# A change to a kernel

A Trainium2 kernel in raw Bass. Each change is traced through the code before it is run; then its result is given, and at the end why.

## The inputs

From the reference program:

~~~python
D_MODEL = 1024
BATCH = 1
SEQ = 512
DEPTH = 2
EPS = 1e-6
MLA_HEADS = 4
MLA_NOPE = 128
MLA_ROPE = 64
MLA_V = 128
MLA_Q_RANK = 384
MLA_KV_RANK = 256
MLA_ROPE_BASE = 10000.0
Q_BLOCK = 128
GLA_HEADS = 4
GLA_DK = 32
GLA_DV = 64
GLA_GATE_RANK = 16
GLA_GATE_NORM = 16.0
GLA_CHUNK = 64
RET_HEADS = 4
RET_DK = 32
RET_DV = 64
RET_CHUNK = 64
RET_ROPE_BASE = 10000.0
D_MIX = MLA_HEADS * MLA_V + GLA_HEADS * GLA_DV + RET_HEADS * RET_DV
IN_SIZES = (MLA_Q_RANK, MLA_KV_RANK, MLA_ROPE,
            GLA_HEADS * GLA_DK, GLA_HEADS * GLA_DK, GLA_HEADS * GLA_DV, GLA_GATE_RANK, GLA_HEADS * GLA_DV,
            RET_HEADS * RET_DK, RET_HEADS * RET_DK, RET_HEADS * RET_DV, RET_HEADS * RET_DV)
D_IN = sum(IN_SIZES)
D_FF = 2816
CONV_W = 3
DEPTH_2 = 1
HEAD_DIM = 64
BRANCH_WIDTH = D_MODEL // 2
A_GROUPS = ((128, 1), (512, 4), (2048, 16))
A_HEADS = BRANCH_WIDTH // HEAD_DIM
B_HEADS = BRANCH_WIDTH // HEAD_DIM
B_KV_HEADS = B_HEADS // 4
M_HEADS = 4
N_MEM = 256
def setup_inputs(seed=0):
    out = dict(first_inputs(seed))
    for name, value in second_inputs(seed + 1).items():
        if name != "x":
            out[name + "_2"] = value
    return out
def setup_inputs(seed=0):
    import zlib
    import numpy as np
    out = dict(_drawn_inputs(seed))
    spreads = {}
    factors = {'mla_q_norm': 3.836,
     'gla_b_gate': 8.0,
     'gla_out_norm': 7.28,
     'ret_out_norm': 7.267,
     'ffn_norm': 2.8,
     'ffn_conv_b': 3.773,
     'q_norm_2': 8.0,
     'k_norm_2': 8.0,
     'g_mem_2': 4.842}
    for name, (base, spread) in spreads.items():
        noise = np.random.default_rng([zlib.crc32(name.encode()), seed]).standard_normal(out[name].shape)
        drawn = base * np.exp(spread * noise) if base else spread * noise
        out[name] = __import__('jax').numpy.asarray(drawn.astype(out[name].dtype))
    for name, factor in factors.items():
        out[name] = (out[name] * factor).astype(out[name].dtype)
    return out
~~~

## The kernel

This version passes the check below. Parts that the changes do not touch are left out, as marked.

~~~python
import math
from collections import defaultdict
from contextlib import ExitStack
from functools import partial
import numpy as np
import concourse.bass as bass
from concourse import mybir
F32 = mybir.dt.float32
F32R = mybir.dt.float32r
BF16 = mybir.dt.bfloat16
U8 = mybir.dt.uint8
ALU = mybir.AluOpType
ACT = mybir.ActivationFunctionType
AX = mybir.AxisListType
P = 128
S = 512
# ... lines 17 to 30 left out
HD = 64
# ... lines 32 to 50 left out
def constants():
# ... lines 52 to 91 left out
    rope = np.stack([mc, ms, rc, rs], 1).astype(f)
    late = np.concatenate([sel[0], sel[1], block64, ac, as_], 1).astype(f)
# ... lines 94 to 103 left out
    return dict(c_main=main, c_rope=rope, c_late=late, c_levels=levels, c_win=win, c_arope=a_rope)
def build(nc, A, out, PER):
    ctx = ExitStack()
    sems = {}
    def sem(name):
        if name not in sems:
            sems[name] = ctx.enter_context(nc.semaphore(name))
        return sems[name]
    with ctx:
# ... lines 113 to 119 left out
        ident, swap64, swap32, dup, dup_swap, causal = (cm[:, i * P:(i + 1) * P] for i in range(6))
# ... lines 121 to 133 left out
        rms_a = sb("rms_a", [P, S])
# ... lines 135 to 180 left out
        conv = rms_a
# ... lines 182 to 184 left out
        sq_b = at("sq_b", 80, [P, 5, S])
# ... lines 186 to 188 left out
        late = at("late", 32, [P, 3 * P + 2 * S])
# ... lines 190 to 196 left out
        q_b = at("q_b", 48, [P, 5, S])
# ... lines 198 to 208 left out
        tmp2 = at("tmp2", 92, [P, S])
# ... lines 210 to 216 left out
        ps = ctx.enter_context(nc.psum_tensor("ps", [P, 8, 512], F32))
# ... lines 218 to 221 left out
        def upto(eng, name, k=None):
            k = count[name] if k is None else k
            return layer[eng] * PER.get(name, 0) + CREDIT.get(name, 0) + k
        def tick(name, by=1):
            count[name] += by
            return by
# ... lines 228 to 257 left out
        def second_chunks():
            out = []
            for hp in range(4):
                for gi in range(A_GROUPS):
                    c0 = (gi * A_HEADS + 2 * hp) * HD
# ... lines 263 to 324 left out
        def a_pairs():
            pairs = []
            for hp in range(A_HEADS // 2):
                buf = qk[:, hp % 2]
                for r in range(RES):
# ... lines 330 to 335 left out
                    for e in range(2):
                        vcol = lambda gi: slice((gi * A_HEADS + 2 * hp + e) * HD, (gi * A_HEADS + 2 * hp + e + 1) * HD)
# ... lines 338 to 340 left out
        def b_pairs():
            pairs = []
            for hp in range(B_HEADS // 2):
                j = hp // 2
                for r in range(RES):
                    score = [(0, S, lambda lo, hp=hp, j=j, r=r: (q_b[lo:lo + 64, hp, r * P:r * P + P], k_b[lo:lo + 64, j, :]))]
                    pairs.append(Pair(score, None, [[v_b[:, c, j * HD:j * HD + HD] for c in range(RES)]] * 2))
# ... lines 348 to 372 left out
        def att_pe(pe, groups, probs, probs_t, fill={}, early={}, roped={}):
# ... lines 374 to 378 left out
            def scores(i):
                if i in roped:
                    pe.wait_ge(sem("roped"), upto(pe, "roped", roped[i]))
# ... lines 382 to 441 left out
        def att_dve(dve, groups, fill={}, early={}):
# ... lines 443 to 457 left out
            for i, it in enumerate(insts):
                dve.wait_ge(sem("score"), upto(dve, "score", base + i + 1))
                if it.mask is not None:
# ... lines 461 to 463 left out
                    dve.tensor_tensor(part, part, table, ALU.add).then_inc(sem("masked"), tick("masked"))
# ... lines 465 to 481 left out
        def pair_pe(pe, pairs, bank, ring, probs, probs_t, inv, fill={}, early=None, roped={}):
            base, pbase, hbase = att_base["pe"], att_base["pe_pair"], att_base["pe_pair"] // RES
            def scores(p):
                if p in roped:
                    pe.wait_ge(sem("roped"), upto(pe, "roped", roped[p]))
# ... lines 487 to 542 left out
        def pair_act(act, pairs, bank, pr, pt, norm, fill={}):
# ... lines 544 to 580 left out
        def pair_dve(dve, pairs, bank, inv, norm, fill={}):
            base, hbase = att_base["dve"], att_base["dve_pair"]
            def reduce(p, e):
# ... lines 584 to 587 left out
                if pairs[p].mask is not None:
                    dve.tensor_tensor(part, part, pairs[p].mask, ALU.add).then_inc(sem("masked"), tick("masked"))
# ... lines 590 to 592 left out
            def invert(h):
# ... lines 594 to 598 left out
                dve.tensor_copy(inv[:].rearrange("p (h d) -> p h d", h=8),
                                r.unsqueeze(2).to_broadcast([P, 8, HD])).then_inc(sem("pair_inv"), tick("pair_inv"))
# ... lines 601 to 630 left out
                act.activation(buf[k], t, ACT.Square).then_inc(sem("sq"), tick("sq"))
                act.wait_ge(sem("sq"), upto(act, "sq"))
        def norm_stat(pe, first, tiles, bank, weights=None):
            for i, t in enumerate(tiles):
                pe.wait_ge(sem("sq"), upto(pe, "sq", first + i + 1))
# ... lines 636 to 638 left out
            ins.then_inc(sem("stat"), tick("stat"))
        def sum_stat(pe, k):
            pe.wait_ge(sem("sq_sum"), upto(pe, "sq_sum", k))
            pe.matmul(ps[:, STAT_BANK, :], ones[:, :], rms_a[:], start=True, stop=True).then_inc(sem("stat"), tick("stat"))
        def norm_factor(act, first, bank, dim, dst):
            act.wait_ge(sem("stat"), upto(act, "stat", first + 1))
            n = dst.shape[-1]
            act.activation(dst, ps[:, bank, 0:n], ACT.Ln, bias=eps[:, 0:1], scale=1.0 / dim).then_inc(sem("log_ms"), tick("log_ms"))
            act.wait_ge(sem("log_ms"), upto(act, "log_ms"))
            act.activation(dst, dst, ACT.Exp, scale=-0.5).then_inc(sem("rms"), tick("rms"))
            act.wait_ge(sem("rms"), upto(act, "rms"))
# ... lines 650 to 681 left out
        def features(pe, slot, half, K, hi, lo, bank, cols=P, n=S, k0=0, first=True, last=True, ready=None, order=None):
# ... lines 683 to 701 left out
        def tokens(pe, slot, half, K, hi, lo, bank, tiles=(0, 1), c0=0, n=256, ready=None):
# ... lines 703 to 738 left out
        def _(sp):
# ... lines 740 to 779 left out
            def swap_halves(hp, j, t):
# ... lines 781 to 784 left out
                if n > 3:
                    sp.wait_ge(sem("roped"), upto(sp, "roped", n - 3))
# ... lines 787 to 789 left out
            for c, (K, parts) in enumerate(second):
                if c == C2_V:
                    sp.wait_ge(sem("stat"), upto(sp, "stat", 2))
# ... lines 793 to 795 left out
                if c == C2_MA:
                    sp.wait_ge(sem("pair_pv"), upto(sp, "pair_pv", PAIRS))
                    sp.dma_start(late[:], A["c_late"]).then_inc(sem("late_loaded"), 16)
# ... lines 799 to 862 left out
        def _(pe):
# ... lines 864 to 891 left out
            with pe.Fori(0, DEPTH) as l:
# ... lines 893 to 955 left out
                        pe.wait_ge(sem("log_ms"), upto(pe, "log_ms", 2))
# ... lines 957 to 964 left out
                for t in range(2 * C_UKV, 2 * C_OUT):
                    tile(t, 2, kv_hi, kv_lo, "f" if t < 2 * C_UKV + 4 else "t")
                    if t == 2 * C_UKV + 1:
# ... lines 968 to 970 left out
                        pe.matmul(ps[:, 7, :], dup[0:64, :], kg[0:64, :], start=True, stop=True).then_inc(sem("rot"), tick("rot"))
                        for j in range(2):
                            pe.matmul(ps[:, 5 + j, :], swap64, qr[:, j, :], start=True, stop=True).then_inc(sem("rot"), tick("rot"))
                pe.wait_ge(sem("tile_copied"), upto(pe, "tile_copied", 2 * C_OUT))
                pe.wait_ge(sem("roped"), upto(pe, "roped", 3))
                def ret_halves():
                    for j in range(2):
                        pe.matmul(ps[:, 3 * j, :], swap32, lin[:, 2 + j, :], start=True, stop=True).then_inc(sem("rot"), tick("rot"))
                def ret_pairs(first):
                    if first == 0:
                        pe.wait_ge(sem("roped"), upto(pe, "roped", 5))
# ... lines 982 to 1030 left out
                            j = 3 * q + part
                            split_ready(C_DOWN + 6 * i + j)
                            pe.wait_ge(sem("hid_lo"), upto(pe, "hid_lo", 8 * part + K))
                            for half in range(2):
                                if part == 0:
                                    pe.wait_ge(sem("tile_copied"), upto(pe, "tile_copied", T_DOWN + 4 * i + 2 * q + half - 3))
                                features(pe, j % 2, half, K, hid_hi, hid_lo, 2 * q + half, k0=8 * part,
                                             first=part == 0, last=part == 2).then_inc(sem("tile_done"), tick("tile_done"))
                count["tile_done"] = 2 * CH_LAYER
            end_layer("pe")
            layer[pe] = 2
            att_base.update(pe=0, pe_o=0)
            sum_stat(pe, 0)
            norm_stat(pe, 0, tiles_of(sq_2), 6)
            def tile2(t, kind="f", K=KD, hi=h_hi, lo=h_lo, n=S, ready=None, part=None):
                c, half = t // 2, t % 2
                b = bank2[t]
                if part == 1:
                    features(pe, c % 2, half, K, hi, lo, b, first=False,
                             order=range(K // 2, K)).then_inc(sem("tile_done"), tick("tile_done"))
                    return
                if half == 0:
                    split_ready(c)
                if before2[t] is not None:
                    pe.wait_ge(sem("tile_copied"), upto(pe, "tile_copied", before2[t] + 1))
                if part == 0:
                    features(pe, c % 2, half, K, hi, lo, b, last=False, order=range(K // 2))
                    return
                if kind == "f":
                    ins = features(pe, c % 2, half, K, hi, lo, b, n=n, ready=ready)
                elif kind == "t":
                    ins = tokens(pe, c % 2, half, K, hi, lo, b, (2 * half, 2 * half + 1), ready=ready)
                else:
                    ins = tokens(pe, c % 2, half, K, hi, lo, b, (half,))
                ins.then_inc(sem("tile_done"), tick("tile_done"))
            def chunk2(c, *a, **kw):
                tile2(2 * c, *a, **kw)
                tile2(2 * c + 1, *a, **kw)
            def turn_branch(first):
                for k in range(4):
                    for r in range(RES):
                        ins = pe.transpose(ps[:, 4 + k, r * P:r * P + P], o_br[:, r, k * P:k * P + P], ident)
                    ins.then_inc(sem("o_turned"), tick("o_turned"))
            def merge_tile(c0, k, first, part=None):
                if k % 4 == 2:
                    pe.wait_ge(sem("h_lo"), upto(pe, "h_lo", first + 4))
                if k % 4 < 2:
                    tile2(2 * c0 + k, part=part)
                else:
                    tile2(2 * c0 + k, K=4, hi=gt_hi, lo=gt_lo)
            split_ready(0)
            two_tiles(pe, 0, KD, h_hi, h_lo, bank2[0:2], (P, P), 0)
            chunk2(1)
            chunk2(2)
            for t in range(12):
                tile2(2 * C2_V + t, "t")
            def values_copied():
                pe.wait_ge(sem("tile_copied"), upto(pe, "tile_copied", 2 * C2_V + 12))
            def next_tile(hp, j, part):
                t = 2 * (C2_QK + 3 * hp + 3) + j
                tile2(t, part=part)
            pair_pe(pe, a_pairs(), A_BANKS, 1, prob2, prob2_t, inv_a,
                    fill=slots(*[(SLOT_A[hp][2 * j + part], partial(next_tile, hp, j, part))
                                 for hp in range(4) for j in range(6) for part in range(2)]),
                    early=values_copied, roped={RES * hp: 6 * hp + 6 for hp in range(4)})
            chunk2(C2_GA)
            pe.wait_ge(sem("tile_copied"), upto(pe, "tile_copied", 2 * C2_GA))
            pe.wait_ge(sem("norm_kept"), upto(pe, "norm_kept", RES))
            for t in range(NT):
                ins = pe.transpose(ps[:, T_BANK, t * P:t * P + P], v_feat[:, t * P:t * P + P], ident)
            ins.then_inc(sem("v_turned"), 1)
            def stat_b(j):
# ... lines 1103 to 1130 stand in the diff
                ins = pe.matmul(ps[:, 4 + j, :], late[:, j * P:j * P + P], q_b[:, 4, :], start=True, stop=True)
            ins.then_inc(sem("k_spread"), tick("k_spread"))
            pe.wait_ge(sem("k_b"), upto(pe, "k_b", 2))
            pe.wait_ge(sem("v_kept"), 1)
            pair_pe(pe, b_pairs(), B_BANKS, 2, prob_b, prob_bt, inv_b,
                    fill=slots(*[(i, partial(merge_tile, C2_MA, k, 8, part)) for i, (k, part) in SLOT_B.items()]))
            chunk2(C2_GB)
            pe.wait_ge(sem("mem_loaded"), 16)
            for k in range(KD):
                if k > 3:
                    pe.wait_ge(sem("mem_t"), upto(pe, "mem_t", k - 3))
                for t in range(2):
                    ins = pe.transpose(ps[:, 4 + k % 4, t * P:t * P + P], mem_in[:, t, k * P:k * P + P], ident)
                ins.then_inc(sem("mem_turned"), tick("mem_turned"))
            tile2(2 * C2_GB + 2)
            pe.wait_ge(sem("mem_t"), upto(pe, "mem_t", 8))
            norm_stat(pe, 13, tiles_of(mem_sq), STAT_BANK)
            tile2(2 * C2_GB + 3)
            pe.wait_ge(sem("pair_out"), upto(pe, "pair_out", 2 * RES))
            chunk2(C2_MQ)
            chunk2(C2_MQ + 1)
            pe.wait_ge(sem("h_lo"), upto(pe, "h_lo", 20))
            for j in range(4):
                chunk2(C2_KV + j, "f" if j < 2 else "m", hi=mem_hi, lo=mem_lo, n=N_MEM)
            pe.wait_ge(sem("tile_copied"), upto(pe, "tile_copied", 2 * C2_MB))
            pe.wait_ge(sem("h_lo"), upto(pe, "h_lo", 24))
            att_pe(pe, m_groups(), prob2, prob2_t,
                   fill={i: partial(merge_tile, C2_MB, k, 20) for i, k in FILL_M.items()})
            chunk2(C2_GM)
            pe.wait_ge(sem("o_norm"), upto(pe, "o_norm", RES))
            turn_branch(24)
            chunk2(C2_GM + 1)
            for k in range(16):
                merge_tile(C2_MM, k, 24)
            split_ready(C2_OUT)
            for t in (2 * C2_OUT, 2 * C2_OUT + 1):
                pe.wait_ge(sem("tile_copied"), upto(pe, "tile_copied", before2[t] + 1))
            two_tiles(pe, C2_OUT % 2, KD, h_hi, h_lo, [bank2[2 * C2_OUT + i] for i in range(2)], (P, P), 28)
            for t in range(2 * C2_OUT + 2, 2 * C2_OUT + KD):
                tile2(t)
            sum_stat(pe, KD - 1)
            for r in range(RES):
                pe.wait_ge(sem("out_full"), upto(pe, "out_full", r + 1))
                for q in range(2):
                    if 2 * r + q > 1:
                        pe.wait_ge(sem("out_copied"), upto(pe, "out_copied", 2 * r + q - 1))
                    for k in range(4):
                        ins = pe.transpose(ps[:, 4 + q, k * P:k * P + P], out_t[:, 4 * q + k, r * P:r * P + P], ident)
                    ins.then_inc(sem("out_turned"), tick("out_turned"))
            end_layer("pe")
        @block.scalar
        def _(act):
            def copy_tile(tile, bank, dst, rows=P, func=ACT.Copy, n=S, **kw):
                act.wait_ge(sem("tile_done"), upto(act, "tile_done", tile + 1))
                src = ps[0:rows, bank, 0:n]
                if len(dst.shape) == 3:
                    src = src.rearrange("p (a n) -> p a n", a=dst.shape[1])
                act.activation(dst, src, func, **kw).then_inc(sem("tile_copied"), tick("tile_copied"))
                act.wait_ge(sem("tile_copied"), upto(act, "tile_copied"))
            def high(c, slot, K, loaded):
                n = K * 256
                act.wait_ge(sem(f"w_loaded{slot}"), upto(act, f"w_loaded{slot}", 16 * loaded))
                act.activation(w_hi[:, slot, 0:n], w_raw[:, slot, 0:n], ACT.Copy).then_inc(sem("w_high"), 1)
            act.preload_act_table_set("natural_log_exp_and_others")
            for k in range(KD):
                act.wait_ge(sem("init_turn"), k + 1)
                act.activation(x_t[:, k], ps[:, MAIN + k % 4, :], ACT.Copy).then_inc(sem("init_xt"), 1)
            for l in range(DEPTH):
                act.wait_ge(sem("gains_turned"), l + 1)
                act.activation(gains[:, l], ps[:, l, 0:G_N], ACT.Copy).then_inc(sem("init_gains"), 1)
# ... lines 1201 to 1207 left out
            with act.Fori(0, DEPTH) as l:
# ... lines 1209 to 1213 left out
                norm_factor(act, 0, STAT_BANK, D, rms_a[:])
# ... lines 1215 to 1239 left out
                for t, d in enumerate(z_dst):
# ... lines 1241 to 1274 left out
                    if t == 13:
                        lin_turned(0, kd_t, 4)
                        norm_factor(act, 1, 7, Q_RANK, rms_a[:])
# ... lines 1278 to 1280 left out
                norm_factor(act, 2, 5, KV_RANK, rms_b[:])
# ... lines 1282 to 1329 left out
                norm_factor(act, 3, STAT_BANK, D, rms_f[:])
# ... lines 1331 to 1357 left out
                            high(C_DOWN + 6 * i + j + 2, j % 2, DOWN_K[(j + 2) % 3],
                                 sum(dmas[j % 2][:C_DOWN // 2]) + 2 * (3 * i + j // 2 + 2))
                        for half in range(2):
                            act.wait_ge(sem("tile_done"), upto(act, "tile_done", 2 * (C_DOWN + 6 * i + 3 * q + 2) + half + 1))
                            dst = (b_sb[:], rms_f[:])[half] if q == 0 else a_pad[:, half, 0:S]
                            act.activation(dst, ps[:, 2 * q + half, :], ACT.Copy).then_inc(sem("tile_copied"), 1)
                            act.wait_ge(sem("tile_copied"), upto(act, "tile_copied", T_DOWN + 4 * i + 2 * q + half + 1))
                        j = 3 * q + 2
                        high(C_DOWN + 6 * i + j + 2, j % 2, DOWN_K[(j + 2) % 3],
                             sum(dmas[j % 2][:C_DOWN // 2]) + 2 * (3 * i + j // 2 + 2))
                count["tile_copied"] = TILES_LAYER
            end_layer("act")
            layer[act] = 2
            att_base.update(act=0)
            act.preload_act_table_set("natural_log_exp_and_others")
            act.wait_ge(sem("x_down"), upto(act, "x_down", 0))
            norm_factor(act, 0, STAT_BANK, D, rms_a[:])
            for k in range(KD):
                act.wait_ge(sem("x1_full"), upto(act, "x1_full", k + 1))
                act.activation(sq_2[:, k], x1[k], ACT.Square).then_inc(sem("sq"), tick("sq"))
                act.wait_ge(sem("sq"), upto(act, "sq"))
            norm_factor(act, 1, 6, D, rms_a[:])
            parts_act(act, 0, [h_hi[:, k] for k in range(KD)], fulls3)
            def copy2(tile, dst, **kw):
                copy_tile(tile, bank2[tile], dst, **kw)
                c = tile // 2 + 2
                if tile % 2 and c < len(second):
                    slot, n = c % 2, second[c][0] * 128
                    loaded = sum(len(p_) for _, p_ in second[slot:c + 1:2])
                    act.wait_ge(sem(f"w_loaded{slot}"), upto(act, f"w_loaded{slot}", 16 * loaded))
                    for q in range(2):
                        act.activation(w_hi[:, slot, q * n:q * n + n], w_raw[:, slot, q * n:q * n + n],
                                       ACT.Copy).then_inc(sem("w_high"), 1)
            def merge_copy(b, c0, k):
                half, n = k % 2, 2 * (k // 4) + k % 2
                if k % 4 < 2:
                    if k > 3:
                        act.wait_ge(sem("merged"), upto(act, "merged", 8 * b + n - 1))
                    copy2(2 * c0 + k, gate_br[:, half], func=ACT.Tanh, scale=0.5, bias=g2[:, 32 + 8 * b + n:33 + 8 * b + n])
                else:
                    copy2(2 * c0 + k, y_br[:, half], scale=0.5)
            def branch_parts(first):
                parts_act(act, first, [gt_hi[:, k] for k in range(4)], fulls2)
            def copy_qk(hp, j):
                copy2(2 * (C2_QK + 3 * hp if hp else 0) + j, qk[:, hp % 2, j], scale=HD ** -0.5 if j % 2 == 0 else 1.0)
            def copy_b(j):
                copy2(2 * C2_BQ + j, q_b[:, j] if j < 5 else v_feat[:])
            act.wait_ge(sem("x1"), upto(act, "x1", KD))
            for j in range(6):
                copy_qk(0, j)
            for j in range(12):
                copy2(2 * C2_V + j, av[:, 2 * (j % 2):2 * (j % 2) + 2, j // 2 * 256:j // 2 * 256 + 256])
            act.preload_act_table_set("exp_and_others")
            pair_act(act, a_pairs(), A_BANKS, prob2, prob2_t, norm_a,
                     fill=slots(*[(SLOT_A[hp][2 * j + 1], partial(copy_qk, hp + 1, j) if hp < 3 else partial(copy_b, j))
                                  for hp in range(4) for j in range(6)]))
            act.preload_act_table_set("silu_and_others")
            act.wait_ge(sem("pair_out"), upto(act, "pair_out", RES))
            for k in range(2):
                copy2(2 * C2_GA + k, sgates[0][:, k], func=ACT.Silu)
            act.wait_ge(sem("v_turned"), 1)
            act.activation(v_b[:], ps[:, T_BANK, :].rearrange("p (t n) -> p t n", t=NT), ACT.Copy).then_inc(sem("v_kept"), 1)
            act.wait_ge(sem("v_kept"), 1)
            norm_sq(act, tiles_of(q_b), tiles_of(sq_b))
            parts_act(act, 8, [gt_hi[:, k] for k in (0, 1)], fulls2)
            copy2(2 * C2_GA + 2, sgates[0][:, 2], func=ACT.Silu)
            parts_act(act, 8, [gt_hi[:, 2]], fulls2, 2)
            copy2(2 * C2_GA + 3, sgates[0][:, 3], func=ACT.Silu)
            act.preload_act_table_set("natural_log_exp_and_others")
            parts_act(act, 8, [gt_hi[:, 3]], fulls2, 3)
            for j in range(5):
                if j:
                    act.wait_ge(sem("h_norm"), upto(act, "h_norm", j))
                norm_factor(act, 2 + j, 4 + j % 2, HD, rms_a[:])
            act.preload_act_table_set("exp_and_others")
            for k in range(4):
                merge_copy(0, C2_MA, k)
            pair_act(act, b_pairs(), B_BANKS, prob_b, prob_bt, norm_bt,
                     fill=slots(*[(i, partial(merge_copy, 0, C2_MA, k)) for i, (k, part) in SLOT_B.items() if part != 0]))
            act.preload_act_table_set("silu_and_others")
            act.wait_ge(sem("pair_out"), upto(act, "pair_out", 2 * RES))
            for k in range(2):
                copy2(2 * C2_GB + k, sgates[1][:, k], func=ACT.Silu)
            for k in range(KD):
                act.wait_ge(sem("mem_turned"), upto(act, "mem_turned", k + 1))
                if k == 0:
                    act.wait_ge(sem("merged"), upto(act, "merged", 8))
                act.activation(mem_t[:, k], ps[:, 4 + k % 4, 0:N_MEM], ACT.Copy).then_inc(sem("mem_t"), tick("mem_t"))
                act.wait_ge(sem("mem_t"), upto(act, "mem_t"))
            act.wait_ge(sem("mem_turned"), upto(act, "mem_turned", KD))
            norm_sq(act, tiles_of(mem_t), tiles_of(mem_sq))
            for k in range(2, 4):
                copy2(2 * C2_GB + k, sgates[1][:, k], func=ACT.Silu)
            act.preload_act_table_set("natural_log_exp_and_others")
            norm_factor(act, 7, STAT_BANK, D, rms_a[:, 0:N_MEM])
            parts_act(act, 12, [mem_hi[:, k] for k in range(KD)], [f[:, 0:N_MEM] for f in fulls2])
            for j in range(2):
                copy2(2 * C2_MQ + j, q_m[:, j], scale=P ** -0.5)
            branch_parts(20)
            for j in range(2, 4):
                copy2(2 * C2_MQ + j, q_m[:, j], scale=P ** -0.5)
            for j in range(4):
                copy2(2 * C2_KV + j, km[:, j], n=N_MEM)
            for j in range(4):
                copy2(2 * C2_KV + 4 + j, vm[:, j % 2, j // 2 * 256:j // 2 * 256 + 256], n=256)
            act.preload_act_table_set("exp_and_others")
            att_act(act, m_groups(), prob2, prob2_t, fill={i: partial(merge_copy, 1, C2_MB, k) for i, k in FILL_M.items()})
            act.preload_act_table_set("silu_and_others")
            for k in range(4):
                copy2(2 * C2_GM + k, sgates[2][:, k], func=ACT.Silu)
            act.preload_act_table_set("exp_and_others")
            branch_parts(24)
            def merged_high(k):
                act.wait_ge(sem("merged"), upto(act, "merged", 16 + k + 1))
                act.activation(h_hi[:, k], merged[:, k], ACT.Copy).then_inc(sem("h_hi"), tick("h_hi"))
                act.wait_ge(sem("h_hi"), upto(act, "h_hi"))
            for k in range(16):
                merge_copy(2, C2_MM, k)
                if k == 13:
                    for m in range(KD - 2):
                        merged_high(m)
            for m in range(KD - 2, KD):
                merged_high(m)
            act.preload_act_table_set("natural_log_exp_and_others")
            for k in range(KD):
                t = 2 * C2_OUT + k
                act.wait_ge(sem("tile_done"), upto(act, "tile_done", t + 1))
                act.activation(sq_2[:, k], ps[:, bank2[t], :], ACT.Square).then_inc(sem("sq"), tick("sq"))
                act.wait_ge(sem("sq"), upto(act, "sq"))
                copy2(t, out_t[:, k], scale=g2[:, 24 + k:25 + k])
            norm_factor(act, 8, STAT_BANK, D, rms_a[:])
            for r in range(RES):
                for q in range(2):
                    act.wait_ge(sem("out_turned"), upto(act, "out_turned", 2 * r + q + 1))
                    act.activation(out_sb[:, r, q * 512:q * 512 + 512], ps[:, 4 + q, :], ACT.Copy).then_inc(sem("out_copied"), tick("out_copied"))
                    act.wait_ge(sem("out_copied"), upto(act, "out_copied"))
            end_layer("act")
        @block.vector
        def _(dve):
            dve.memset(eps[:], EPS).then_inc(sem("g_scaled"), 1)
            dve.wait_ge(sem("g_scaled"), 1)
            def add_square(x, scratch, first):
                if first:
                    dve.tensor_tensor(rms_a[:], x, x, ALU.mult).then_inc(sem("sq_sum"), tick("sq_sum"))
                else:
                    dve.tensor_tensor(scratch, x, x, ALU.mult).then_inc(sem("sq_tile"), tick("sq_tile"))
                    dve.wait_ge(sem("sq_tile"), upto(dve, "sq_tile"))
                    dve.tensor_tensor(rms_a[:], rms_a[:], scratch, ALU.add).then_inc(sem("sq_sum"), tick("sq_sum"))
                dve.wait_ge(sem("sq_sum"), upto(dve, "sq_sum"))
            for k in range(KD):
                dve.wait_ge(sem("init_xt"), k + 1)
                if k == 0:
                    dve.tensor_tensor(rms_a[:], x_t[:, k], x_t[:, k], ALU.mult).then_inc(sem("sq_sum"), 1)
                else:
                    dve.tensor_tensor(sq_in[:], x_t[:, k], x_t[:, k], ALU.mult).then_inc(sem("init_sq"), 1)
                    dve.wait_ge(sem("init_sq"), k)
                    dve.tensor_tensor(rms_a[:], rms_a[:], sq_in[:], ALU.add).then_inc(sem("sq_sum"), 1)
                dve.wait_ge(sem("sq_sum"), k + 1)
            dve.wait_ge(sem("init_g"), 16 * (1 + 5 + 4))
            dve.tensor_scalar(g2[:, 56:57], g2[:, 56:57], HD ** -0.5, None, ALU.mult).then_inc(sem("g_scaled"), 1)
# ... lines 1518 to 1523 left out
            def rope(no, z, rot, cos, sin, dst, t):
                dve.wait_ge(sem("rot"), upto(dve, "rot", no + 1))
                dve.tensor_tensor(dst, z, cos, ALU.mult).then_inc(sem("rope_cos"), tick("rope_cos"))
                dve.wait_ge(sem("rope_cos"), upto(dve, "rope_cos"))
                dve.tensor_tensor(t, rot, sin, ALU.mult).then_inc(sem("rope_sin"), tick("rope_sin"))
                dve.wait_ge(sem("rope_sin"), upto(dve, "rope_sin"))
                dve.tensor_tensor(dst, dst, t, ALU.add).then_inc(sem("roped"), tick("roped"))
                dve.wait_ge(sem("roped"), upto(dve, "roped"))
# ... lines 1532 to 1537 left out
            with dve.Fori(0, DEPTH) as l:
# ... lines 1539 to 1546 left out
                parts_dve(dve, 0, normed(dve, xs, col(G_ATTN, 8), rms_a[:], 0), hi, lo, fulls1)
# ... lines 1548 to 1560 left out
                dve.tensor_tensor_scan(gl[:, 0], gl[:, 4], gl[:, 3], 0.0, ALU.mult, ALU.add).then_inc(sem("decay_sum"), tick("decay_sum"))
# ... lines 1562 to 1581 left out
                def lin_update(no, u, banks, decay):
# ... lines 1583 to 1587 left out
                    for t in (1, 2):
                        dve.scalar_tensor_tensor(u[:, t], u[:, t - 1], decay(t), u[:, t], ALU.mult,
                                                 ALU.add).then_inc(sem("state"), tick("state"))
                        dve.wait_ge(sem("state"), upto(dve, "state"))
                def lin_silu(no, gate, dst):
                    dve.wait_ge(sem("g_tanh"), upto(dve, "g_tanh", no + 1))
                    dve.scalar_tensor_tensor(dst[:], dst[:], 1.0, tm[:, :, gate:gate + 256], ALU.add,
                                             ALU.mult).then_inc(sem("silu_g"), tick("silu_g"))
                    dve.wait_ge(sem("silu_g"), upto(dve, "silu_g"))
                def lin_squares(no, o_, scratch):
# ... lines 1598 to 1600 left out
                    dve.tensor_reduce(stats[:, 64 + 16 * no:80 + 16 * no], heads16(scratch[:], LIN_DV), AX.X,
                                      ALU.add).then_inc(sem("o_ss"), tick("o_ss"))
# ... lines 1603 to 1631 left out
                parts_dve(dve, PART["q"], normed(dve, [cq[:, k] for k in range(3)], col(G_Q, 3), rms_a[:], 1),
# ... lines 1633 to 1639 left out
                rope(0, ps[:, 7, :], ps[:, 4, :], tab[:, 0], tab[:, 1], kr[:], tmp[:, 2])
                for j in range(2):
                    rope(1 + j, qr[:, j], ps[:, 5 + j, :], tab[:, 0], tab[:, 1], qr[:, j], tmp[:, 2])
                def ret_rope():
                    for j in range(2):
                        rope(3 + j, lin[:, 2 + j], ps[:, 3 * j, :], tab[:, 2], tab[:, 3], lin[:, 2 + j], tmp[:, 2])
# ... lines 1646 to 1657 left out
                def mla_squares(t):
# ... lines 1659 to 1662 left out
                    dve.tensor_reduce(stats[:, 96 + 4 * t:100 + 4 * t], ysq, AX.X, ALU.add).then_inc(sem("ymla_ss"), tick("ymla_ss"))
# ... lines 1664 to 1681 left out
                for m in range(KD):
                    dve.wait_ge(sem("tile_copied"), upto(dve, "tile_copied", 2 * C_OUT + m + 1))
                    dve.tensor_tensor(x_t[:, m], x_t[:, m], tmp[:, m % 2], ALU.add).then_inc(sem("x_mix"), tick("x_mix"))
# ... lines 1685 to 1690 left out
                with dve.Fori(0, KF // 2) as i:
                    for s in range(2):
# ... lines 1693 to 1701 left out
                        for w in (1, 0):
                            dve.scalar_tensor_tensor(conv[:], a_pad[:, s, w:w + S],
                                                                  g[:, bass.ds(G_CONVW + w * KF + f, 1)], conv[:],
                                                                  ALU.mult, ALU.add).then_inc(sem("conv1" if w else "conv"), 1)
# ... lines 1706 to 1720 left out
                dve.memset(rms_a[:], 0.0).then_inc(sem("sq_reset"), tick("sq_reset"))
                with dve.Fori(0, 2) as i:
                    for q in range(2):
                        for part in range(2):
                            split_low(C_DOWN + 6 * i + 3 * q + part + 2, (3 * q + part) % 2, DOWN_K[(part + 2) % 3])
                        for half in range(2):
# ... lines 1727 to 1729 left out
                            x_m = x_t[:, bass.ds(4 * i + j, 1), :].rearrange("p a n -> p (a n)")
                            dve.tensor_tensor(x_m, x_m, src, ALU.add).then_inc(sem("x_down"), 1)
                            dve.wait_ge(sem("x_down"), upto(dve, "x_down", 4 * i + j + 1))
                            dve.tensor_tensor(src, x_m, x_m, ALU.mult).then_inc(sem("sq_tile"), 1)
                            dve.wait_ge(sem("sq_tile"), upto(dve, "sq_tile", KD - 1 + 4 * i + j + 1))
                            if j == 0:
                                dve.wait_ge(sem("sq_reset"), upto(dve, "sq_reset", 1))
                            dve.tensor_tensor(rms_a[:], rms_a[:], src, ALU.add).then_inc(sem("sq_sum"), 1)
                            dve.wait_ge(sem("sq_sum"), upto(dve, "sq_sum", KD + 4 * i + j + 1))
                        split_low(C_DOWN + 6 * i + 3 * q + 4, (3 * q + 2) % 2, DOWN_K[1])
                count["x_down"] = KD
                count["sq_tile"], count["sq_sum"] = 2 * KD - 1, 2 * KD
            end_layer("dve")
            layer[dve] = 2
            att_base.update(dve=0, dve_pv=0)
            by_class = lambda t: t.rearrange("p (n r) -> p r n", r=RES)
            for k in range(KD):
                if k == 0:
                    dve.wait_ge(sem("rms"), upto(dve, "rms", 1))
                dve.scalar_tensor_tensor(x1[k].rearrange("p (r n) -> p r n", r=RES), by_class(x_t[:, k]),
                                                   g2[:, k:k + 1], by_class(rms_a[:]), ALU.mult, ALU.mult).then_inc(sem("x1_full"), tick("x1_full"))
                dve.wait_ge(sem("x1_full"), upto(dve, "x1_full"))
            parts_dve(dve, 0, normed(dve, x1, g2[:, 8:16], rms_a[:], 1), hi, lo, fulls3)
            def branch_parts(b, c0, first):
                def gated(k, dst):
                    dve.wait_ge(sem("tile_copied"), upto(dve, "tile_copied", 2 * c0 + k + 1))
                    if b < 2:
                        src = o_br[:, k, :]
                    else:
                        dve.wait_ge(sem("o_turned"), upto(dve, "o_turned", k + 1))
                        src = ps[:, 4 + k, :]
                    dve.tensor_tensor(dst, src, sgates[b][:, k], ALU.mult).then_inc(sem("h_full"), tick("h_full"))
                    dve.wait_ge(sem("h_full"), upto(dve, "h_full"))
                parts_dve(dve, first, gated, [gt_hi[:, k] for k in range(4)], [gt_lo[:, k] for k in range(4)], fulls2)
            def merge(b, c0, k):
                half, n = k % 2, 2 * (k // 4) + k % 2
                dve.wait_ge(sem("tile_copied"), upto(dve, "tile_copied", 2 * c0 + k + 1))
                dst = merged[:, n]
                term = dst if b == 0 else tmp2[:]
                ins = dve.scalar_tensor_tensor(term, gate_br[:, half], 1.0, y_br[:, half], ALU.add, ALU.mult)
                if b:
                    ins.then_inc(sem("merge_term"), tick("merge_term"))
                    dve.wait_ge(sem("merge_term"), upto(dve, "merge_term"))
                    ins = dve.tensor_tensor(dst, dst, tmp2[:], ALU.add)
                ins.then_inc(sem("merged"), tick("merged"))
                dve.wait_ge(sem("merged"), upto(dve, "merged"))
            dve.wait_ge(sem("win_loaded"), 48)
            dve.tensor_copy(win[:], win_in[:]).then_inc(sem("win_cast"), 1)
            dve.wait_ge(sem("win_cast"), 1)
            def rope_qk(hp, j):
                z, n = qk[:, hp % 2, j], 6 * hp + j
                dve.wait_ge(sem("tile_copied"), upto(dve, "tile_copied", 2 * (C2_QK + 3 * hp if hp else 0) + j + 1))
                dve.wait_ge(sem(f"swapped{n % 4}"), 64 * (n // 4 + 1))
                dve.tensor_tensor(tmp2[:], swapped[:, (n + 2) % 4], a_sin[:], ALU.mult).then_inc(sem("rope_sin"), tick("rope_sin"))
                dve.wait_ge(sem("rope_sin"), upto(dve, "rope_sin"))
                dve.tensor_tensor(z, z, a_cos[:], ALU.mult).then_inc(sem("rope_cos"), tick("rope_cos"))
                dve.wait_ge(sem("rope_cos"), upto(dve, "rope_cos"))
                dve.tensor_tensor(z, z, tmp2[:], ALU.add).then_inc(sem("roped"), tick("roped"))
                dve.wait_ge(sem("roped"), upto(dve, "roped"))
            for j in range(6):
                rope_qk(0, j)
            pair_dve(dve, a_pairs(), A_BANKS, inv_a, norm_a,
                     fill=slots(*[(SLOT_A[hp][2 * j + 1] + 2, partial(rope_qk, hp + 1, j)) for hp in range(3) for j in range(6)]))
            branch_parts(0, C2_GA, 8)
            dve.wait_ge(sem("late_loaded"), 16)
            ax_cos, ax_sin = late[:, 3 * P:3 * P + S], late[:, 3 * P + S:3 * P + 2 * S]
            def norm_b(j):
                dve.wait_ge(sem("rms"), upto(dve, "rms", 2 + j + 1))
                z = q_b[:, j]
                dve.scalar_tensor_tensor(z, z, g2[:, 56 + j // 4:57 + j // 4], rms_a[:], ALU.mult,
# ... lines 1800 to 1806 stand in the diff
            rope_b(1)
            norm_b(2)
            norm_b(3)
            norm_b(4)
            rope_b(2)
            rope_b(3)
            rope_b(4)
            dve.wait_ge(sem("k_spread"), upto(dve, "k_spread", 1))
            for j in range(2):
                dve.tensor_copy(k_b[:, j], ps[:, 4 + j, :]).then_inc(sem("k_b"), tick("k_b"))
                dve.wait_ge(sem("k_b"), upto(dve, "k_b"))
            for k in (2, 3):
                merge(0, C2_MA, k)
            pair_dve(dve, b_pairs(), B_BANKS, inv_b, norm_bt,
                     fill=slots(*[(i, partial(merge, 0, C2_MA, k)) for i, (k, part) in SLOT_B.items() if k % 4 > 1]))
            parts_dve(dve, 12, normed(dve, [mem_t[:, k] for k in range(KD)], g2[:, 16:24], rms_a[:, 0:N_MEM], 7),
                      [mem_hi[:, k] for k in range(KD)], [mem_lo[:, k] for k in range(KD)], [f[:, 0:N_MEM] for f in fulls2])
            branch_parts(1, C2_GB, 20)
            att_dve(dve, m_groups(), fill={i: partial(merge, 1, C2_MB, k) for i, k in FILL_M.items() if k % 4 > 1})
            branch_parts(2, C2_GM, 24)
            def merged_low(k):
                dve.wait_ge(sem("h_hi"), upto(dve, "h_hi", 28 + k + 1))
                dve.tensor_tensor(h_lo[:, k], merged[:, k], h_hi[:, k].bitcast(F32), ALU.subtract).then_inc(sem("h_lo"), tick("h_lo"))
                dve.wait_ge(sem("h_lo"), upto(dve, "h_lo"))
            for k in (2, 3, 6, 7, 10, 11):
                merge(2, C2_MM, k)
            for m in range(KD - 2):
                merged_low(m)
            for k in (14, 15):
                merge(2, C2_MM, k)
            for m in range(KD - 2, KD):
                merged_low(m)
            for k in range(1, KD):
                dve.wait_ge(sem("sq"), upto(dve, "sq", 21 + k + 1))
                dve.tensor_tensor(rms_a[:], sq_2[:, 0] if k == 1 else rms_a[:], sq_2[:, k], ALU.add).then_inc(sem("sq_sum"), tick("sq_sum"))
                dve.wait_ge(sem("sq_sum"), upto(dve, "sq_sum"))
            dve.wait_ge(sem("rms"), upto(dve, "rms", 9))
            dve.wait_ge(sem("x1"), upto(dve, "x1", KD))
            for r in range(RES):
                c = slice(r * P, r * P + P)
                dve.tensor_tensor(out_t[:, :, c], out_t[:, :, c], rms_a[:, c].unsqueeze(1).to_broadcast([P, KD, P]),
                                  ALU.mult).then_inc(sem("out_scaled"), tick("out_scaled"))
                dve.wait_ge(sem("out_scaled"), upto(dve, "out_scaled"))
                dve.tensor_tensor(out_t[:, :, c], out_t[:, :, c], x_t[:, :, c], ALU.add).then_inc(sem("out_full"), tick("out_full"))
                dve.wait_ge(sem("out_full"), upto(dve, "out_full"))
            end_layer("dve")
        return total
PER_LAYER = {
    "tab_loaded": 16, "ymla": 1, "stat": 4, "tile_done": 2 * CH_LAYER, "gate": 1, "lvl_a": 10, "kd_turned": 2,
    "u_sum": 2, "o_lin": 4, "rot": 5, "score": 16, "pt_done": 16, "pv": 16, "y_turned": 8, "log_ms": 4, "rms": 4,
    "h_hi": 29, "tile_copied": TILES_LAYER, "gk": 1, "gate_abs": 1, "gate_exp": 1, "gate_ln": 1, "decay_exp": 2,
    "lvl_abs": len(LEVELS), "lvl_exp": len(LEVELS), "sq": 5, "held_act": 5, "g_tanh": 2, "kd_t": 2, "o_copied": 4,
    "o_log": 2, "o_rms": 2, "p_exp": 16, "pt_copied": 16, "ymla_log": 1, "ymla_rms": 1, "conv0": KF, "silu": KF,
    "hid_hi": KF, "g": 2, "h_full": 13, "h_lo": 29, "reset": 2, "amat0": 1, "gate_min": 1, "gate_log": 1,
    "decay_sum": 1, "decay_rest": 1, "lvl_diff": len(LEVELS), "held_dve": 8, "lvl_kept": 9, "lvl_q": len(LEVELS),
    "lvl_k": len(LEVELS), "lin_qk": 4, "silu_g": 2, "um": 4, "state": 4, "o_sq": 2, "o_ss": 2, "o_scaled": 2,
    "y_lin": 2, "rope_cos": 5, "rope_sin": 5, "roped": 5, "masked": 16, "nmax": 16, "lvl_head": 3, "rinv": 4,
    "o_norm": 4, "ymla_sq": 4, "ymla_ss": 4, "x_mix": 8, "sq_sum": 16, "sq_tile": 15, "pad": 1, "conv1": KF,
    "conv": KF, "silu_scaled": KF, "hid_lo": KF, "sq_reset": 1, "x_down": 8, "w_split": CH_LAYER,
    "w_high": CH_LAYER, "w_loaded0": 16 * 49, "w_loaded1": 16 * 51,
}
_INS = ["x", "attn_norm", "w_in", "mla_q_norm", "mla_w_uq", "mla_kv_norm", "mla_w_ukv", "mla_out_norm", "gla_w_gate",
        "gla_b_gate", "gla_out_norm", "ret_out_norm", "w_out", "ffn_norm", "ffn_w_up", "ffn_conv_w", "ffn_conv_b",
        "ffn_w_down", "final_norm", "mem_2", "g_pre_2", "w_in_2", "b_merge_2", "q_norm_2", "k_norm_2", "g_mem_2",
        "w_mem_kv_2", "w_br_a_2", "w_br_b_2", "w_br_m_2", "w_out_2", "g_post_2"]
def kernel(**inputs):
    import numpy as _np
    import concourse.bacc as _bacc
    from concourse import mybir as _mybir
    from concourse.bass_utils import run_bass_kernel_spmd as _run
# ... lines 1877 to 1885 left out
~~~

## The check

Each version is built for the chip and then run in the instruction-level simulator with its race detector on. The run must end, and the outputs must be finite and agree with the reference within bounds. A version can fail by a data race, a semaphore race, a deadlock, NaN or inf, wrong values, a read of memory that it has not written, or a refusal by the build. The simulator fills memory that was never written with NaN and refuses most reads of bytes that still belong to an earlier tile. The race detector takes semaphore waits and drains, with what follows from them, as order. Queue order serves between TensorE's matmuls and transposes, except in the row-tile case below; on another engine it does not order a compute instruction's write after an earlier compute instruction's read, whatever the distance. It also counts as data races, when nothing orders them, two engines on one PSUM bank and 32-partition quadrant, reads included; two matmuls from different row tiles of one tiling mode into one bank and quadrant; and two Pool instructions in which different Q7 cores both read or both write the same 16 partitions, the cores being counted from each operand's start partition. A wait on an engine's compute instruction covers its earlier compute instructions. Most reads of SBUF or PSUM bytes last written under another tensor's name are refused, padding included.

## Change 1, to the kernel above

~~~diff
--- before.py
+++ after.py
@@ -1103,28 +1103,18 @@
                 pe.wait_ge(sem("sq"), upto(pe, "sq", 8 + j + 1))
                 pe.matmul(ps[:, 4 + j % 2, :], late[:, 2 * P:3 * P], sq_b[:, j], start=True,
                           stop=True).then_inc(sem("stat"), tick("stat"))
-            def turn_b(j):
-                pe.wait_ge(sem("h_norm"), upto(pe, "h_norm", j + 1))
-                if j > 1:
-                    pe.wait_ge(sem("roped"), upto(pe, "roped", 24 + j - 1))
-                pe.matmul(ps[:, 6 + j % 2, :], swap32, q_b[:, j, :], start=True, stop=True).then_inc(sem("rot"), tick("rot"))
             tile2(2 * C2_GA + 2)
             pe.wait_ge(sem("late_loaded"), 16)
             stat_b(0)
             stat_b(1)
             tile2(2 * C2_GA + 3)
             merge_tile(C2_MA, 0, 8)
-            turn_b(0)
-            turn_b(1)
             stat_b(2)
             stat_b(3)
             merge_tile(C2_MA, 1, 8)
             pe.wait_ge(sem("h_norm"), upto(pe, "h_norm", 3))
             stat_b(4)
-            turn_b(2)
-            turn_b(3)
             merge_tile(C2_MA, 2, 8)
-            turn_b(4)
             merge_tile(C2_MA, 3, 8)
             pe.wait_ge(sem("roped"), upto(pe, "roped", 29))
             for j in range(2):
@@ -1800,7 +1790,15 @@
                                          ALU.mult).then_inc(sem("h_norm"), tick("h_norm"))
                 dve.wait_ge(sem("h_norm"), upto(dve, "h_norm"))
             def rope_b(j):
-                rope(j, q_b[:, j], ps[:, 6 + j % 2, :], ax_cos, ax_sin, q_b[:, j], tmp2[:])
+                z = q_b[:, j]
+                dve.stream_shuffle(tmp2[:], z, [i ^ 16 for i in range(32)]).then_inc(sem("b_swap"), tick("b_swap"))
+                dve.wait_ge(sem("b_swap"), upto(dve, "b_swap"))
+                dve.tensor_tensor(tmp2[:], tmp2[:], ax_sin, ALU.mult).then_inc(sem("rope_sin"), tick("rope_sin"))
+                dve.wait_ge(sem("rope_sin"), upto(dve, "rope_sin"))
+                dve.tensor_tensor(z, z, ax_cos, ALU.mult).then_inc(sem("rope_cos"), tick("rope_cos"))
+                dve.wait_ge(sem("rope_cos"), upto(dve, "rope_cos"))
+                dve.tensor_tensor(z, z, tmp2[:], ALU.add).then_inc(sem("roped"), tick("roped"))
+                dve.wait_ge(sem("roped"), upto(dve, "roped"))
             norm_b(0)
             norm_b(1)
             rope_b(0)
~~~

### Trace

**Step 1. The hunks.**
- Hunk 1a (PE) deletes `turn_b`: a wait on `h_norm` j+1, a wait on `roped` 24+j-1 for j > 1, a matmul of `swap32` with `q_b[:, j, :]` into bank 6 + j%2, and a tick of `rot`.
- Hunk 1b deletes the five calls. `turn_b(0)` and `turn_b(1)` stood between `merge_tile(C2_MA, 0, 8)` and `stat_b(2)`. `turn_b(2)` and `turn_b(3)` followed `stat_b(4)`, and `turn_b(4)` followed `merge_tile(C2_MA, 2, 8)`.
- Hunk 2 (DVE) makes `rope_b` a `stream_shuffle` of `q_b[:, j]` into `tmp2` with mask `i ^ 16`. It is followed by three tensor_tensor ops and uses a new semaphore `b_swap`.

**Step 2. Is the shuffle legal, and is its source written?**
`z = q_b[:, j]` is [128, 512] and `tmp2` is [128, 512], both in SBUF, and both start at partition 0. The mask has 32 entries and `i ^ 16` stays in 0..31. The Trainium skill page on VectorE lists STREAM_SHUFFLE as a 32-way permute that runs at 1x. `q_b[:, 0]` was last written by `norm_b(0)`, followed by `dve.wait_ge(sem("h_norm"), upto(dve, "h_norm"))`. That orders the read.

**Step 3. Does the shuffle give the same values as `swap32`?**
Axial heads of 64 split into two 32-wide parts with halves of 16, which matches `i ^ 16` in each block of 32. The contents of `swap32` and the signs in `as_` are in lines left out. The names point to a plain permutation with the sign in the table, but printed lines do not confirm it. This stays open as a smaller risk.

**Step 4. DVE order inside the new `rope_b`.**
The shuffle writes `tmp2` and the `b_swap` wait follows. The multiply by `ax_sin` is in place and the `rope_sin` wait follows. `z` is then multiplied by `ax_cos`, after the shuffle that read it was waited for, and the `rope_cos` wait follows. The sum ticks `roped`. For the next j, `tmp2` is rewritten after the `roped` wait. `ax_cos` and `ax_sin` come from `late`, behind `dve.wait_ge(sem("late_loaded"), 16)`. No hazard is left here.

**Step 5. Semaphore counts.**
`roped` in this section is 24 after branch A (4 × 6). The five `rope_b` calls bring it to 29, which is what `pe.wait_ge(sem("roped"), upto(pe, "roped", 29))` asks. `rot` has no printed waiter left in the second part, because `rope` is called there no more. `b_swap` is created lazily by `sem(name)` and is only counted on DVE, which gives targets 1 to 5. `sp` looks at `roped` only for branch A's swaps. Nothing here can starve.

**Step 6. Which waits left with `turn_b`, and what did they protect?**
`stat_b(j)` prints as a wait on `sq` 8+j+1, then `pe.matmul(ps[:, 4 + j % 2, :], ...)`. Its banks are 4, 5, 4, 5, 4 for j = 0..4. The reader is `norm_factor(act, 2 + j, 4 + j % 2, HD, rms_a[:])`, whose Ln reads `ps[:, bank, 0:n]`, all 512 columns. So `stat_b(2)` must follow the Ln of j = 0 in bank 4, and `stat_b(3)` must follow the Ln of j = 1 in bank 5.
Before the change, `turn_b(0)` waited for `h_norm` 1. `norm_b(0)` ticks that after `rms` 3, and ACT ticks `rms` 3 after the first Ln. `turn_b(1)` waited for `h_norm` 2, which covered bank 5 likewise. Both preceded `stat_b(2)`.

**Step 7. Does anything else order `stat_b(2)` behind the first Ln?**
PE now runs: `stat_b(0)`, `stat_b(1)`, `tile2(2 * C2_GA + 2)`'s successor `tile2(2 * C2_GA + 3)`, `merge_tile(C2_MA, 0, 8)`, `stat_b(2)`.
- The `sq` wait for j = 2 is `sq` 11. ACT issues all five squares in `norm_sq(act, tiles_of(q_b), tiles_of(sq_b))`, before copying tile 2·C2_GA+2 and before any `norm_factor` of this group. It says nothing about an Ln.
- `merge_tile(C2_MA, 0, 8)` has k % 4 = 0, so it takes no `h_lo` wait. Its `before2` wait names an earlier tile's copy. The latest earlier one is 2·C2_GA+3, and ACT copies that before `parts_act(act, 8, [gt_hi[:, 3]], fulls2, 3)` and before the norm loop.
- `split_ready(C2_MA)` waits for a weight split. The high part of chunk C2_GA+2 is made in `copy2` of tile 2·C2_GA+1, if C2_MA is that chunk, which the tile sequence suggests. The low split's engine is in lines left out, and DVE's printed second section has no such split between these points.
- Beyond the `sq` wait in `stat_b(2)`, PE has no later wait before the matmul.

**Step 8. Run it with values.**
ACT: copies 2·C2_GA+3, preloads a table set, does `parts_act`, waits for `stat` 3, then issues Ln on bank 4. After that it does Exp, waits for `h_norm` 1, and issues Ln on bank 5. DVE must finish `norm_b(0)` in between.
PE: after `merge_tile(C2_MA, 0, 8)` it issues `stat_b(2)` into bank 4 and `stat_b(3)` straight into bank 5. Neither waits on `log_ms`, `rms` or `h_norm`. Bank 4, all quadrants, thus has an ACT read and a TensorE write that nothing orders, and bank 5 has the same pair. The PSUM page names TensorE write against ScalarE read on one bank and quadrant as a collision. If the matmul lands first, the factor for j = 0 or 1 also comes from the wrong head pair.

**Step 9. The remaining places.**
`stat_b(4)` into bank 4 keeps its `pe.wait_ge(sem("h_norm"), upto(pe, "h_norm", 3))`, which covers the Ln of j = 2. The `k_spread` matmuls into banks 4 and 5 sit behind `roped` 29, which follows all five `norm_b` calls. `q_b[:, 4, :]` is read by PE after the same wait. Banks 6 and 7 lose their writer, and the DVE reads of them are gone too, so later users gain freedom without a conflict.

**Step 10. Weighing.**
Counts balance, so a hang is unlikely, and the shuffle looks legal. The fault is the reuse of banks 4 and 5 by `stat_b(2)` and `stat_b(3)` with the `h_norm` 1 and 2 waits gone. The missing order holds on every schedule, while wrong numbers need the matmul to win. The forecast is a data race in PSUM, first on bank 4 or bank 5. A hidden sign in `swap32` ranks behind it.

Verdict before the run: it fails with a data race (chance of passing: 5 in 100).

### Result

The version failed with a data race.

~~~text
PsumBankConflict: PSUM bank conflict (core 0): Activation READ(ps) and the earlier PE WRITE(ps) both use PSUM bank 4, partitions 0-31, and nothing orders them: the earlier instruction is PE instruction #7727 and engine Activation is only synchronized with PE instructions through #7702.
Prior Instruction I-5621 :  PE Matmult wait:S[sq]>=21 out=[dt.float32@ps_set+2048:[[4096, 128], [1, 512]]] in=[dt.float32@sq_b_95_set+1024:[[2560, 128], [1, 512]], dt.float32@late_99_set+256:[[1408, 128], [1, 128]]] start_tensor_calc=True stop_tensor_calc=True tile_size=(128, 128) tile_position=(0, 0)  update:S[stat]++1
Current Instruction I-9621 : ACT Activation wait:S[stat]>=11 out=[dt.float32@rms_a_set:[[512, 128], [1, 512]]] in=[dt.float32@ps_set+2048:[[4096, 128], [1, 512]], dt.float32@eps_set:[[1, 128], [1, 1]], 0.015625, 0] func=ActivationFunctionType.Ln  update:S[log_ms]++1
~~~

## Trying a fix

Steps 6 to 8 found this. PE #7727 waits for `sq` 21, that is 10 + 11, so it is `stat_b(2)` writing bank 4. The Activation Ln waits for `stat` 11, that is 8 + 3, so it belongs to j = 0. `stat_b(3)` has the same gap on bank 5; one wait for `h_norm` 2 covers both.

~~~diff
--- before.py
+++ after.py
@@ -1110,4 +1110,5 @@
             tile2(2 * C2_GA + 3)
             merge_tile(C2_MA, 0, 8)
+            pe.wait_ge(sem("h_norm"), upto(pe, "h_norm", 2))
             stat_b(2)
             stat_b(3)
~~~

`h_norm` 2 follows `rms` 4 and so both Ln reads of banks 4 and 5, which closes both places. No cycle arises: `norm_b(0)` and `norm_b(1)` need only `stat_b(0)` and `stat_b(1)`, already issued. No tick is added. `stat_b(4)` keeps its wait for `h_norm` 3. What remains is the open point of step 3, a sign hidden in `swap32`, which would now show as wrong values, or a left-out user of the deleted waits. Both look unlikely. Chance of passing: 88 in 100.

The patched version passed the check.

The run confirms that with `h_norm` 2 awaited before `stat_b(2)` nothing else fails the check; the patched version was not run on a chip. It cures the fault and keeps the shuffle. It asks for a little more than the banks need, as the deleted `turn_b(1)` did: `stat_b(2)` needs only `h_norm` 1. The bank 5 half was not tested alone. "need only `stat_b(0)` and `stat_b(1)`" is too narrow: both calls also follow `branch_parts(0, C2_GA, 8)` and `late_loaded`.

## Why change 1 failed

The message and the PSUM page of the Trainium skill state the rule: a TensorE write and a ScalarE read on one bank and quadrant have to be ordered. Before the change, the `h_norm` waits in `turn_b(0)` and `turn_b(1)` did that. By that page a chip whose accesses overlap would report a collision and could return wrong reads; a matmul landing first would also replace the statistic.

The trace in hindsight. The forecast was right. Step 6 decided it: it listed the two waits that left with `turn_b(0)` and `turn_b(1)` and tied them to banks 4 and 5. Step 7 rested partly on left-out lines (`before2`, `split_ready`); the message confirms its conclusion for bank 4. Step 3's doubt about `swap32` and the sign is settled for the simulator's values, since the patched version keeps the shuffle and passes. The bank 5 pair of step 8 was never reported; the patched version orders it by the same wait. Step 10 is too narrow where it says that wrong numbers need the matmul to win: by the PSUM page, a read that overlaps the write can return wrong data as well.

To carry over. When a change deletes instructions together with their semaphore waits, list each deleted wait and check which later access relied on it. Here these were writes into reused PSUM banks that had to follow another engine's reads.
